# A change to a kernel

A Trainium2 kernel in Tile. Each change is traced through the code before it is run; then its result is given, and at the end why.

## The inputs

From the reference program:

~~~python
D_MODEL = 1024
BATCH = 1
SEQ = 512
DEPTH = 1
GRID_W = 64
CTX_LEN = 256
EPS = 1e-6
MLA_HEADS = 8
MLA_NOPE = 64
MLA_ROPE = 32
MLA_V_HEAD = 64
MLA_Q_LORA = 384
MLA_KV_LORA = 256
MLA_WIDTH = MLA_HEADS * MLA_V_HEAD
MLA_SCALE = (MLA_NOPE + MLA_ROPE) ** -0.5
ROPE_AXIS_DIM = MLA_ROPE // 2
ROPE_THETA = 10000.0
Q_BLOCK = 128
GLA_HEADS = 4
GLA_HEAD_K = 128
GLA_HEAD_V = 128
GLA_KEY = GLA_HEADS * GLA_HEAD_K
GLA_VALUE = GLA_HEADS * GLA_HEAD_V
GLA_QSCALE = GLA_HEAD_K ** -0.5
GATE_RANK = 16
GATE_NORM = 16.0
GLA_CHUNK = 64
D_FF = 2816
CONV_W = 3
IN_SPLITS = (MLA_Q_LORA, MLA_KV_LORA, MLA_ROPE, GLA_KEY, GLA_KEY, GLA_VALUE, GLA_VALUE, 2 * GATE_RANK, 2 * D_MODEL)
IN_COLS = sum(IN_SPLITS)
DEPTH_2 = 4
N_MIXERS = 3
N_A = (DEPTH_2 + 2) // 3
N_B = (DEPTH_2 + 1) // 3
N_C = DEPTH_2 // 3
D_RNN = 1280
A_HEADS = 16
A_HEAD_DIM = D_RNN // A_HEADS
A_CONV = 4
LRU_C = 8.0
D_SGU = D_MODEL
SGU_CHUNK = 128
SGU_GROUPS = 8
SGU_GROUP_DIM = D_SGU // SGU_GROUPS
C_CONV = 3
def setup_inputs(seed=0):
    out = dict(first_inputs(seed))
    for name, value in second_inputs(seed + 1).items():
        if name != "x":
            out[name + "_2"] = value
    return out
def setup_inputs(seed=0):
    import zlib
    import numpy as np
    out = dict(_drawn_inputs(seed))
    spreads = {}
    factors = {'b_ada': 2.752,
     'norm1_g': 3.047,
     'q_norm_g': 8.0,
     'kv_norm_g': 7.597,
     'gla_b_decay': 6.361,
     'gla_norm_g': 6.332,
     'conv_b': 39.556,
     'a_gate_a_b_2': 3.757,
     'norm2_g': 7.045}
    for name, (base, spread) in spreads.items():
        noise = np.random.default_rng([zlib.crc32(name.encode()), seed]).standard_normal(out[name].shape)
        drawn = base * np.exp(spread * noise) if base else spread * noise
        out[name] = jnp.asarray(drawn.astype(out[name].dtype))
    for name, factor in factors.items():
        out[name] = (out[name] * factor).astype(out[name].dtype)
    return out
~~~

## The kernel

This version passes the check below. Parts that the changes do not touch are left out, as marked.

~~~python
from contextlib import ExitStack
import numpy as np
import concourse.bass as bass
import concourse.tile as tile
from concourse import mybir
F32 = mybir.dt.float32
F32R = mybir.dt.float32r
AF = mybir.ActivationFunctionType
ALU = mybir.AluOpType
PSUM = bass.MemoryType.PSUM
P = 128
D = 1024
KD = D // P
T = 512
TC = 256
TA = T + TC
EPS = 1e-6
HEADS = 8
Q_LORA, KV_LORA = 384, 256
MLA_SCALE = 96 ** -0.5
GH = 4
CH = 64
GLA_QSCALE = 128 ** -0.5
GATE_NORM = 16.0
D_FF = 2816
KF = D_FF // P
D_RNN = 1280
KR = D_RNN // P
# ... lines 29 to 34 stand in the diff
    ("final_g", 8), ("norm_mix_g_2", 32), ("norm_mlp_g_2", 32), ("final_norm_g_2", 8),
    ("a_conv_w_2", 8 * KR), ("a_conv_b_2", 2 * KR), ("a_gate_a_b_2", 2 * KR), ("a_gate_x_b_2", 2 * KR),
    ("a_lambda_2", 2 * KR), ("b_norm_g_2", 8), ("c_conv_w_2", 24),
]
_OFF = {}
_n = 0
for _name, _w in _VECS:
# ... lines 42 to 47 stand in the diff
        self.uid = 0
        self.pend, self.waiting = None, []
    def pool(self, **kw):
        if kw.get("space") is not bass.MemoryType.DRAM:
            kw["reuse_waits"] = "tile"
        return self.tc.tile_pool(**kw)
    def after(self, first, then):
        self.tc.add_manual_dep(getattr(then, "ins", then), getattr(first, "ins", first).name,
                               mybir.DependencyInfo(mybir.DependencyClass.NoSync, mybir.DependencyReason.DATA),
                               reason="order on an engine")
    def v(self, name, i=0, n=1):
        o = _OFF[name] + i
        return self.vecs[:, o:o + n]
    def nm(self, s):
        self.uid += 1
        return f"{s}{self.uid}"
    def panel(self, src, n, lo_eng="dve"):
        nc = self.nc
        raw = self.wp.tile([P, PANEL], F32, tag="wraw", name=self.nm("wraw"), bufs=self.raw_bufs)
        hi = self.wp.tile([P, PANEL], F32R, tag="whi", name=self.nm("whi"), bufs=self.hl_bufs)
        lo = self.wp.tile([P, PANEL], F32R, tag="wlo", name=self.nm("wlo"), bufs=self.hl_bufs)
        nc.sync.dma_start(raw[:, :n], src)
        nc.scalar.copy(hi[:, :n], raw[:, :n])
        e = nc.vector if lo_eng == "dve" else nc.gpsimd
        e.tensor_tensor(lo[:, :n], raw[:, :n], hi[:, :n].bitcast(F32), ALU.subtract)
        return hi, lo
    def feed(self, srcs, ahead=2):
        got = []
        for i in range(len(srcs) + ahead):
            if i < len(srcs):
# ... lines 78 to 83 stand in the diff
        mm(out, wh, xl, start=False, stop=False)
        mm(out, wl, xh, start=False, stop=stop)
    def gemm(self, out, panels, xh, xl, nk, xs=slice(0, T), k0=0, start=True, stop=True, order=None):
        ks = list(order if order is not None else range(nk))
        for i, k in enumerate(ks):
            hi, lo, o = panels[k]
            self.mm3(out, hi[:, o:o + P], lo[:, o:o + P], xh[:, k0 + k, xs], xl[:, k0 + k, xs],
                     start and i == 0, stop and i == len(ks) - 1)
    def panel_k(self, src, nk, lo_eng="dve"):
        hi, lo = self.panel(src, nk * P, lo_eng)
        return [(hi, lo, k * P) for k in range(nk)]
    def group(self, ops):
        last = len(ops) - 1
        ops = [self.nc.tensor.matmul(*o, start=i == 0, stop=i == last) for i, o in enumerate(ops)]
        for i in range(1, last + 1):
            self.after(ops[0], ops[i])
            if i < last:
                self.after(ops[i], ops[last])
    def inv_rms(self, rc, ssqs, dim, pool, ps, extra=None):
        nc = self.nc
        n = len(ssqs)
        ops = [(ps[:, 2 * j:2 * j + 2], ssqs[j][i], self.ones[:, 0:2]) for i in range(len(ssqs[0])) for j in range(n)]
        self.group(ops)
        w = pool.tile([P, 2, 16], F32, tag="rms_w", name=self.nm("rmsw"), bufs=2)
        mean, t = w[:, 0, :n], w[:, 1, :n]
        nc.vector.tensor_scalar(mean, ps[:, 0:2 * n:2], 1.0 / dim, None if extra is not None else EPS, ALU.mult,
                                *([] if extra is not None else [ALU.add]))
        if extra is not None:
# ... lines 112 to 118 left out
    def spread(self, out, rc, n, pool, ps, copy=None):
# ... lines 120 to 123 left out
        nc.vector.tensor_tensor(rl, rc, rh.bitcast(F32), ALU.subtract)
        wide = lambda v: v.rearrange("p (j o) -> p j o", o=1).to_broadcast([P, n, P])
        diag = self.ident.rearrange("p (o t) -> p o t", o=1).to_broadcast([P, n, P])
        for i, part in enumerate((rh.bitcast(F32), rl)):
            dg = pool.tile([P, n, P], F32R, tag=f"rms_d{i}", name=self.nm("rmsd"), bufs=1)
            nc.vector.tensor_tensor(dg, diag, wide(part), ALU.mult)
# ... lines 130 to 133 left out
        if out is not None:
            (copy or nc.scalar.copy)(out, ps[:, :n * P])
# ... lines 136 to 141 left out
    def split(self, hi, lo, src, hi_eng="act", lo_eng="dve"):
        nc = self.nc
        if hi_eng == "act":
            nc.scalar.copy(hi, src)
        elif hi_eng == "dve":
            nc.vector.tensor_copy(hi, src)
        else:
            nc.gpsimd.tensor_copy(hi, src)
        e = nc.vector if lo_eng == "dve" else nc.gpsimd
        e.tensor_tensor(lo, src, hi.bitcast(F32), ALU.subtract)
    def sq_add(self, acc, k, last, src, pool, n, scale=1.0, eng=None, apart=False):
        nc = self.nc
        if k == 0:
            nc.scalar.activation(acc, src, AF.Square, scale=scale)
            return
        s = pool.tile([P, n], F32, tag="sq", name=self.nm("sq"), bufs=2)
        nc.scalar.activation(s, src, AF.Square, scale=scale)
        if k == last and apart:
            return s
        (nc.vector if k == last else eng or nc.gpsimd).tensor_tensor(acc, acc, s, ALU.add)
    def consts(self, pool):
        nc, A = self.nc, self.A
# ... lines 164 to 178 left out
    def ada_rest(self, pool, psp):
        nc, A = self.nc, self.A
        for j in range(2, 6):
            acc = pool.tile([P, D], F32, tag="adacc", name=self.nm("adacc"), bufs=1)
            for k in range(KD):
                raw = self.wp.tile([P, PANEL], F32, tag="wraw", name=self.nm("wraw"), bufs=self.raw_bufs)
                nc.sync.dma_start(raw, A["w_ada"][j - 2, k])
                if k == 0:
                    nc.vector.tensor_scalar(acc, raw, self.s2[:, k, 0:1], None, ALU.mult)
                else:
                    nc.vector.scalar_tensor_tensor(acc, raw, self.s2[:, k, 0:1], acc, ALU.mult, ALU.add)
# ... lines 190 to 197 left out
    def norm1(self, psp, psf, psb, evict_q, then):
        nc, A = self.nc, self.A
        with self.pool(name="n1", bufs=1) as pool:
            xa = pool.tile([P, KD, TA], F32, name="xa")
            pair = {}
            def first(k):
                raw = self.wp.tile([P, PANEL], F32, tag="wraw", name=self.nm("wraw"), bufs=self.raw_bufs)
                nc.sync.dma_start(raw[:, :640], A["w_first"][k])
                yield None
                hl = []
                for t in ("whi", "wlo"):
                    if k % 2 == 0:
                        pair[t] = self.wp.tile([P, PANEL], F32R, tag=t, name=self.nm(t), bufs=self.hl_bufs)
                    hl.append((pool.tile([P, 256], F32R, tag=t + "kv", name=self.nm(t), bufs=8),
# ... lines 212 to 220 left out
            row = self.wp.tile([P, PANEL], F32, tag="wraw", name=self.nm("row"),
                               bufs=self.raw_bufs)[:32, :].rearrange("p (q c) -> p q c", q=2)
            def ada(q):
                ps = psp.tile([P, 512], F32, tag="mm", name=self.nm("ps"))
                for h in range(2):
                    raw = pool.tile([P, 4, 512], F32, tag="adaw", name=self.nm("adaw"), bufs=4)
# ... lines 227 to 247 left out
            def fetch(p):
                raws = []
                for h in range(2):
                    raws.append(pool.tile([P, 4, 512], F32, tag="adaw", name=self.nm("adaw"), bufs=4))
                    nc.sync.dma_start(raws[h], A["w_ada01"][p, h])
                return raws
            def sums(p, i, raws):
# ... lines 255 to 269 left out
                ks = slice(2 * p, 2 * p + 2)
# ... lines 271 to 280 left out
                           psp.tile([P, 512], F32, tag="mm", name=self.nm("psr")) if a == 0 else fl)
# ... lines 282 to 310 left out
            pq = [psp.tile([P, 512], F32, tag="mm", name=self.nm("ps")) for _ in range(3)]
            for k in range(KD):
# ... lines 313 to 318 left out
                hi, lo = pans[k]
# ... lines 320 to 343 left out
            for k in range(KD):
# ... lines 345 to 352 left out
                hi, lo = pans[k]
# ... lines 354 to 366 left out
        A = self.A
# ... lines 368 to 371 left out
    def mla_prep(self, at, aq, G, Wd, stage, dr, psp, psb, pkv, qacc, feed, first, fill):
        nc, A = self.nc, self.A
# ... lines 374 to 379 left out
        got = [first]
        def panel():
            hi, lo = got.pop() if got else next(feed)
            return [(hi, lo, k * P) for k in range(KD)]
        def gk(h):
            pan = panel()
# ... lines 386 to 389 left out
        def gq(h):
            pan = panel()
            ps = psp.tile([P, 512], F32, tag="mm", name=self.nm("ps"))
# ... lines 393 to 395 left out
        def gv(js):
            ps = [psp.tile([P, 512], F32, tag="mm", name=self.nm("ps")) for _ in js]
            for h in range(4):
                hi, lo = next(feed)
                for jj, j in enumerate(js):
                    for kk in range(2):
                        k = 2 * h + kk
                        if j < 4:
                            xh, xl = self.xh[:, k, j * P:(j + 1) * P], self.xl[:, k, j * P:(j + 1) * P]
                        else:
                            o = (j - 4) * P
                            xh, xl = self.ch[:, k, o:o + P], self.cl[:, k, o:o + P]
# ... lines 408 to 412 left out
        with self.pool(name="at0", bufs=1) as a0:
# ... lines 414 to 416 left out
            for m in range(2):
                src = pkv[m][:, :TA]
# ... lines 419 to 429 left out
            self.inv_rms(rc, blocks(acc, 6), KV_LORA, a0, psp.tile([P, 512], F32, tag="mm", name=self.nm("psr")))
            self.inv_rms(rcq, blocks(qacc, 4), Q_LORA, a0, psp.tile([P, 512], F32, tag="mm", name=self.nm("psr")))
            hv, lv = next(feed)
            for j in range(6):
                ps = psp.tile([P, 512], F32, tag="mm", name=self.nm("ps"))
# ... lines 435 to 446 left out
            for p in range(4):
                ps = psb.tile([P, 1024], F32, tag="big", name=self.nm("ps"))
                pan = [(hk, lk, (2 * p + k) * P) for k in range(2)]
# ... lines 450 to 455 left out
            self.spread(rq, rcq, 4, a0, psp.tile([P, 512], F32, tag="mm", name=self.nm("psr")))
# ... lines 457 to 459 left out
        with self.pool(name="atr", bufs=1) as a0:
            pan = panel()
# ... lines 462 to 480 left out
            wdr = self.wp.tile([P, PANEL], F32, tag="wraw", name="wdr", bufs=self.raw_bufs)[:96, :]
# ... lines 482 to 484 left out
        self.at, self.psp, self.W, self.Q = aq.enter_context(self.pool(name="aq", bufs=1)), psp, {}, {}
# ... lines 486 to 496 left out
        return pool.tile([P, 512], F32, tag=tag, name=self.nm("ps"))
    def gates(self, stage, dr):
        nc, A = self.nc, self.A
        for i in range(20):
            pan = self.panel_k(A["w_in"][9 + i], KD, self.fill_lo)
# ... lines 502 to 505 left out
    def br_mla(self, stage, dr, oh, ol):
        nc, A = self.nc, self.A
        for m in range(KD):
            if m % 2 == 0:
                pan = self.panel_k(A["w_br_mla"][m // 2], 8, self.fill_lo)
# ... lines 511 to 514 left out
    def queries(self, h):
        nc, A, Kh, Kl, W = self.nc, self.A, self.Kh, self.Kl, self.W
# ... lines 517 to 520 left out
        ps = self.bank(self.psp)
        pan = [(hq, lq, (3 * odd + k) * P) for k in range(3)]
        self.gemm(ps, pan, self.qh, self.ql, 3)
        Q32 = self.at.tile([P, T], F32, tag="Q32", name=self.nm("Q32"), bufs=1)
        qt = self.at.tile([P, T], F32, tag="qt", name=self.nm("qt"), bufs=1)
# ... lines 526 to 534 left out
    def attention(self, wk, o32, psp, psb, fill):
        nc, A = self.nc, self.A
        Kh, Kl, Q, TH, PM = self.Kh, self.Kl, self.Q, {}, {}
# ... lines 538 to 553 left out
        def turn(h, qb):
            Pm = PM.pop((h, qb))
            if qb % 2 == 0:
                TH[h] = (wk.tile([P, 6, 256], F32R, tag="Th", name=self.nm("Th"), bufs=2),
# ... lines 558 to 561 left out
                pt = psp.tile([P, 512], F32, tag="mm", name=self.nm("pt"))
# ... lines 563 to 570 left out
            po = psp.tile([P, 512], F32, tag="mm", name=self.nm("po"))
# ... lines 572 to 597 left out
    def gla(self, gp, G, Wd, y32, dr, psp, psb, fill):
        nc, A = self.nc, self.A
# ... lines 600 to 610 left out
        def tl(name, n, bufs=1):
            return gp.tile([P, n], F32, tag=name, name=self.nm(name), bufs=bufs)
        for h in range(GH):
# ... lines 614 to 625 left out
            for d in range(2):
# ... lines 627 to 662 left out
                    pt = psp.tile([P, 512], F32, tag="mm", name=self.nm("pt"))
# ... lines 664 to 667 left out
                order = [4, 5, 0, 1, 2, 3] if d == 0 else [5, 4, 3, 2, 1, 0]
                prev = None
                for jj in range(0, 6, 2):
                    pu = psp.tile([P, 512], F32, tag="mm", name=self.nm("pu"))
# ... lines 672 to 688 left out
                pa = psp.tile([P, 512], F32, tag="mm", name=self.nm("pa"))
# ... lines 690 to 699 left out
            po = psp.tile([P, 512], F32, tag="mm", name=self.nm("po"))
            ops = []
# ... lines 702 to 719 left out
        self.inv_rms(rc, sqs, P, gp, psp.tile([P, 512], F32, tag="mm", name=self.nm("psr")))
        for h in range(GH):
            fill(2 if h == 0 else 1)
            ps = psp.tile([P, 512], F32, tag="mm", name=self.nm("psr"))
# ... lines 724 to 733 left out
    def merge(self, y32, dr, psp, open_x):
        nc, A = self.nc, self.A
        with self.pool(name="mg", bufs=1) as mp:
            yh = mp.tile([P, 4, T], F32R, name="yh")
            yl = mp.tile([P, 4, T], F32R, name="yl")
            mh = mp.tile([P, KD, T], F32R, name="mh")
            ml = mp.tile([P, KD, T], F32R, name="ml")
            for k in range(4):
                self.split(yh[:, k, :], yl[:, k, :], y32[:, k, :])
            gh = mp.tile([P, KD], F32, name="gh")
            nc.vector.tensor_scalar(gh, self.mods[:, 2, :], 0.5, None, ALU.mult)
            for m in range(KD):
                if m % 2 == 0:
                    pan = self.panel_k(A["w_br_gla"][m // 2], 8)
                sg = [mp.tile([P, T], F32, tag=f"sg{b}", name=self.nm("sg"), bufs=3) for b in range(3)]
# ... lines 749 to 753 left out
                ps = psp.tile([P, 512], F32, tag="mm", name=self.nm("ps"))
                self.gemm(ps, pan[4 * (m % 2):4 * (m % 2) + 4], yh, yl, 4)
# ... lines 756 to 758 left out
                self.split(mh[:, m, :], ml[:, m, :], sg[0])
                if m == 6:
                    feed = self.feed([(A["w_out"][i], D) for i in range(KD)], 1)
                    first = next(feed)
            open_x()
            for m in range(KD):
                hi, lo = first if m == 0 else next(feed)
                pan = [(hi, lo, k * P) for k in range(KD)]
                ps = psp.tile([P, 512], F32, tag="mm", name=self.nm("ps"))
                self.gemm(ps, pan, mh, ml, KD)
                xm = self.x[:, m, :]
                nc.vector.scalar_tensor_tensor(xm, ps, gh[:, m:m + 1], xm, ALU.mult, ALU.add)
                self.sq_last = self.sq_add(self.acc, m, KD - 1, xm, self.sp, T, eng=nc.vector, apart=True)
    def ffn(self, sp):
        nc, A, tc = self.nc, self.A, self.tc
        with self.pool(name="ff", bufs=1) as fp, self.pool(name="ffp", bufs=8, space=PSUM) as psp:
            hh = fp.tile([P, KF, T], F32R, name="hh")
            hl = fp.tile([P, KF, T], F32R, name="hl")
            acc = self.acc
            acc2 = self.rb
            r = self.bank(psp)
            self.rsqrt(None, (acc, self.sq_last), T, D, sp, self.bank(psp), r)
            ac = fp.tile([P, KD], F32, name="ac2")
            nc.vector.scalar_tensor_tensor(ac, self.mods[:, 4, :], 1.0, self.v("norm2_g", 0, 8), ALU.add, ALU.mult)
            for k in range(KD):
                u = fp.tile([P, T], F32, tag="u", name=self.nm("u"), bufs=2)
                sh, xh = self.mods[:, 3, k:k + 1], self.xh[:, k, :]
                nc.vector.scalar_tensor_tensor(u, self.x[:, k, :], ac[:, k:k + 1], r, ALU.mult, ALU.mult)
                nc.scalar.activation(xh, u, AF.Identity, bias=sh)
                nc.vector.scalar_tensor_tensor(self.xl[:, k, :], u, sh, xh.bitcast(F32), ALU.add, ALU.subtract)
# ... lines 789 to 791 left out
            for j in range(KF):
                pan = self.panel_k(A["w_up"][2 * j], KD, "pool" if j < 2 else "dve")
                pg = psp.tile([P, 512], F32, tag="mm", name=self.nm("ps"))
                self.gemm(pg, pan, self.xh, self.xl, KD)
                pan = self.panel_k(A["w_up"][2 * j + 1], KD, "pool" if j < 1 else "dve")
                pv = psp.tile([P, 512], F32, tag="mm", name=self.nm("ps"))
                self.gemm(pv, pan, self.xh, self.xl, KD)
                t = pads[j % 2]
                nc.scalar.copy(t[:, 1:9, 1:65], pg.rearrange("p (r c) -> p r c", c=64))
                a = fp.tile([P, T], F32, tag="cacc", name=self.nm("cacc"), bufs=2)
                av = a.rearrange("p (r c) -> p r c", c=64)
                for i in range(9):
                    src = t[:, i // 3:i // 3 + 8, i % 3:i % 3 + 64]
                    w = self.v("conv_w", i * KF + j)
                    if i == 0:
                        nc.vector.tensor_scalar(av, src, w, self.v("conv_b", j), ALU.mult, ALU.add)
                    else:
                        nc.vector.scalar_tensor_tensor(av, src, w, av, ALU.mult, ALU.add)
                nc.scalar.activation(a, a, AF.Gelu)
                nc.vector.tensor_tensor(a, a, pv, ALU.mult)
                self.split(hh[:, j, :], hl[:, j, :], a)
            fg2 = fp.tile([P, KD], F32, name="fg2")
            nc.vector.tensor_tensor(fg2, self.v("final_g", 0, 8), self.v("norm_mix_g_2", 0, 8), ALU.mult)
            for m in range(KD):
                ps = psp.tile([P, 512], F32, tag="mm", name=self.nm("ps"))
                for k0 in (0, 8, 16):
                    n = min(8, KF - k0)
                    pan = self.panel_k(A["w_down"][m, :, k0 * P:(k0 + n) * P], n)
                    self.gemm(ps, pan, hh, hl, n, k0=k0, start=k0 == 0, stop=k0 == 16)
                xm = self.x[:, m, :]
                nc.vector.scalar_tensor_tensor(xm, ps, self.mods[:, 5, m:m + 1], xm, ALU.mult, ALU.add)
                self.operand(m, fg2[:, m:m + 1])
                self.sq_add(acc, m, KD - 1, xm, sp, T)
                self.sq_add(acc2, m, KD - 1, xm, fp, T, scale=self.v("final_g", m))
        def norms(psp):
            blocks = lambda t: [[t[:, j * P:(j + 1) * P]] for j in range(4)]
            rc = sp.tile([P, 4, 4], F32, name="rcf")
            ps = [self.bank(psp) for _ in range(2)]
            self.inv_rms(rc[:, 0, :], blocks(acc), D, sp, ps[0])
            nc.vector.tensor_tensor(rc[:, 1, :], rc[:, 0, :], rc[:, 0, :], ALU.mult)
            self.inv_rms(rc[:, 2, :], blocks(acc2), D, sp, ps[1], extra=rc[:, 1, :])
            nc.vector.tensor_tensor(rc[:, 3, :], rc[:, 2, :], rc[:, 0, :], ALU.mult)
            yield 1
            self.spread(self.rb, rc[:, 3, :], 4, sp, self.bank(psp))
            r = sp.tile([P, T], F32, tag="sq", name="rfin", bufs=2)
            self.spread(r, rc[:, 0, :], 4, sp, self.bank(psp))
            for m in range(KD):
                xm = self.x[:, m, :]
                nc.vector.scalar_tensor_tensor(xm, xm, self.v("final_g", m), r, ALU.mult, ALU.mult)
        return norms
    def operand(self, m, g):
        nc = self.nc
        nc.scalar.activation(self.xh[:, m, :], self.x[:, m, :], AF.Copy, scale=g)
        nc.vector.scalar_tensor_tensor(self.xl[:, m, :], self.x[:, m, :], g, self.xh[:, m, :].bitcast(F32), ALU.mult,
                                       ALU.subtract)
    def bank(self, psp):
        return psp.tile([P, 512], F32, tag="mm", name=self.nm("ps"))
# ... lines 849 to 855 stand in the diff
    def norm(self, psp, pool):
        self.rc = pool.tile([P, 4], F32, tag="rms_c", name=self.nm("rmsc"), bufs=2)
        self.inv_rms(self.rc, [[self.acc[:, j * P:(j + 1) * P]] for j in range(4)], D, pool, self.bank(psp))
        yield 1
        self.spread(self.rb, self.rc, 4, pool, self.bank(psp))
    def norm_next(self, psp, pool):
        self.pend = self.norm(psp, pool)
    def step(self):
        if self.pend is not None and next(self.pend, 0) == 0:
            self.pend = None
            q, self.waiting = self.waiting, []
            for fn in q:
                fn()
    def when(self, fn):
        if self.pend is None:
            fn()
        else:
            self.waiting.append(fn)
    def flush(self):
# ... lines 875 to 908 stand in the diff
        nc, A, tc = self.nc, self.A, self.tc
        with self.pool(name="rg", bufs=1) as rp:
            lam = self.v("a_lambda_2", j * KR, KR)
            def sm(name):
                return rp.tile([P, KR], F32, tag=name, name=self.nm(name), bufs=1)
            e, z, z2, s, sl = sm("se"), sm("sz"), sm("sz2"), sm("ss"), sm("sl")
            nc.scalar.activation(e, lam, AF.Abs)
            nc.scalar.activation(e, e, AF.Exp, scale=-1.0)
            nc.vector.tensor_scalar(z, e, 2.0, None, ALU.add)
            nc.vector.reciprocal(z, z)
            nc.vector.tensor_tensor(z, z, e, ALU.mult)
# ... lines 920 to 937 left out
            hs = rp.tile([P, 3, T], F32R, name="hs")
# ... lines 939 to 944 left out
            gsrc = lambda g: [(gw[j, g, :, a:min(2560, a + PANEL)], min(2560, a + PANEL) - a)
                              for a in range(0, 2560, PANEL)]
            win = lambda i: (A["a_w_in"][j, i], D)
            feed = self.feed([win(KR + m) for m in range(7)] + gsrc(0) + [win(KR + m) for m in range(7, KR)]
                             + [win(0), win(1)] + gsrc(1) + [win(m) for m in range(2, KR)]
                             + [(A["a_w_out"][j, m, :, k0 * P:(k0 + 5) * P], 5 * P) for m in range(KD) for k0 in (0, 5)])
            def tile8():
                hi, lo = next(feed)
                ps = self.bank(psp)
                self.gemm(ps, [(hi, lo, k * P) for k in range(KD)], self.xh, self.xl, KD)
                return ps
            def conv(m):
                ps = tile8()
                def evict():
                    t = pads[m % 2]
                    nc.vector.tensor_tensor(t[:, 3:], ps, self.rb, ALU.mult)
                    xm = xc[:, m, :]
                    w = lambda k: self.v("a_conv_w_2", (j * 4 + k) * KR + m)
                    nc.scalar.activation(xm, t[:, 3:], AF.Identity, scale=w(3), bias=self.v("a_conv_b_2", j * KR + m))
                    for k in (2, 1, 0):
                        nc.vector.scalar_tensor_tensor(xm, t[:, k:k + T], w(k), xm, ALU.mult, ALU.add)
                    self.split(yh[:, m, :], yl[:, m, :], xm, "act", "pool")
                self.when(evict)
                self.step()
            def halo(g):
# ... lines 970 to 974 left out
                h = hs.bitcast(F32)
                for i, y in enumerate((yh, yh, yl)):
# ... lines 977 to 982 left out
            def gates(g):
                tas, idx = [], 0
                for m in range(5):
                    gm = 5 * g + m
                    for w in range(2):
                        ps = self.bank(psp)
                        if idx % 8 == 0:
                            hi, lo = next(feed)
                            mid = lambda v: v[32:64, :512].rearrange("p (i n c) -> p i n c", n=2, c=P)[:, :, 1, :]
                            nc.scalar.copy(mid(hi), mid(lo.bitcast(F32)))
                        o = (idx % 8) * P
                        idx += 2
                        near = slice(o + P, o + 2 * P)
                        self.mm3(ps, hi[:, o:o + P], lo[:, o:o + P], yh[:, gm, :], yl[:, gm, :], True, False)
                        if m % 2:
                            self.mm3(ps, hi[:, near], lo[:, near], hah[:, m // 2, :], hal[:, m // 2, :], False, True)
                        else:
                            nc.tensor.matmul(ps, hi[:96, near], hs[:96, m // 2, :], start=False, stop=True)
# ... lines 1001 to 1003 left out
                        if w == 0:
                            tas.append(tg)
# ... lines 1006 to 1008 left out
            def lru(g, tas):
                eas = []
                first = self.act_last
                for m in range(5):
# ... lines 1013 to 1015 left out
                    eas.append(ea)
                    i = nc.scalar.activation(ea, ta, AF.Exp, scale=sl2[:, gm:gm + 1], bias=sl2[:, gm:gm + 1])
                    self.after(first, i)
                    last = nc.scalar.activation(ta, ta, AF.Tanh, scale=sl[:, gm:gm + 1], bias=sl[:, gm:gm + 1])
# ... lines 1020 to 1022 left out
                for ta in tas:
                    self.act_last = nc.scalar.activation(ta, ta, AF.Sqrt, scale=-0.25)
                    self.after(last, self.act_last)
                for m in range(5):
                    ta, ea, xm = tas[m], eas[m], xc[:, 5 * g + m, :]
                    nc.vector.scalar_tensor_tensor(ta, ea, 1.0, ta, ALU.add, ALU.mult)
                    nc.vector.tensor_tensor(xm, xm, ta, ALU.mult)
                    nc.vector.tensor_tensor_scan(xm, ea, xm, 0.0, ALU.mult, ALU.add)
                    yield 1
            def steps(gen, n):
                for _ in range(n):
# ... lines 1034 to 1065 left out
            done = 1
            for m in range(4, KR):
                gate(m)
                steps(run, 1)
                for i in range(done, min(m + 1, done + 2)):
                    gelu(i)
                    done = i + 1
            for m in range(KD):
                ps = self.bank(psp)
                for k0 in (0, 5):
                    hi, lo = next(feed)
# ... lines 1077 to 1079 left out
    def sgu(self, psp, sp, g_next):
        nc, A, tc = self.nc, self.A, self.tc
        with self.pool(name="sg", bufs=1) as gp:
# ... lines 1083 to 1091 left out
            for half in range(2):
                pss = [psp.tile([P, 512], F32, tag="mm", name=self.nm("ps")) for _ in range(4)]
                for h in range(4):
                    hi, lo = self.panel(A["b_w_v"][half, :, h * PANEL:(h + 1) * PANEL], PANEL)
# ... lines 1096 to 1121 left out
            for m in range(KD):
                pan = self.panel_k(A["b_w_u"][m], KD)
                ps = psp.tile([P, 512], F32, tag="mm", name=self.nm("ps"))
# ... lines 1125 to 1128 left out
                pm = psp.tile([P, 512], F32, tag="mm", name=self.nm("ps"))
# ... lines 1130 to 1138 left out
            for m in range(KD):
                pan = self.panel_k(A["b_w_out"][m], KD)
                ps = psp.tile([P, 512], F32, tag="mm", name=self.nm("ps"))
# ... lines 1142 to 1144 left out
    def shortconv(self, psp, sp, g_next):
        nc, A, tc = self.nc, self.A, self.tc
        with self.pool(name="sc", bufs=1) as cp:
# ... lines 1148 to 1154 left out
            for m in range(KD):
                pss = []
                for w in range(3):
                    pan = self.panel_k(A["c_w_in"][3 * m + w], KD)
                    ps = psp.tile([P, 512], F32, tag="mm", name=self.nm("ps"))
                    self.gemm(ps, pan, self.xh, self.xl, KD)
                    pss.append(ps)
# ... lines 1162 to 1174 left out
                self.split(yh[:, m, :], yl[:, m, :], a)
            for m in range(KD):
                pan = self.panel_k(A["c_w_out"][m], KD)
                ps = psp.tile([P, 512], F32, tag="mm", name=self.nm("ps"))
                self.gemm(ps, pan, yh, yl, KD)
                self.residual(m, ps, g_next(m), sp)
            self.norm_next(psp, sp)
    def finish(self, pool, psp):
        nc = self.nc
        r = self.bank(psp)
        self.rsqrt(None, (self.acc, self.sq_last), T, D, self.sp, self.bank(psp), r)
# ... lines 1186 to 1189 left out
def emit(tc, A, out, only=None):
    k = K(tc, A, out)
    nc = tc.nc
    with ExitStack() as st:
        cpool = st.enter_context(k.pool(name="const", bufs=1))
        k.raw_bufs, k.hl_bufs = 3, 2
        k.consts(cpool)
        def open_sp():
            k.sp = st.enter_context(k.pool(name="sp", bufs=1, side="right"))
            k.rb = k.sp.tile([P, T], F32, name="rb")
            k.acc = k.sp.tile([P, T], F32, name="acc_x")
        xp = st.enter_context(k.pool(name="xop", bufs=1))
        k.xh = xp.tile([P, KD, T], F32R, name="xh")
        k.xl = xp.tile([P, KD, T], F32R, name="xl")
        wst = st.enter_context(ExitStack())
        k.wp = wst.enter_context(k.pool(name="wp", bufs=1))
        if only is None or "a" in only:
            with k.pool(name="pa", bufs=1) as pa, ExitStack() as sps, ExitStack() as st2:
# ... lines 1208 to 1221 left out
                Wd = pa.tile([96, D], F32R, name="Wd")
                with ExitStack() as sa:
# ... lines 1224 to 1227 left out
                    def evict_q(m, ps):
                        g = k.v("q_norm_g", m)
                        nc.scalar.activation(k.qh[:, m, :], ps, AF.Identity, scale=g)
                        nc.vector.scalar_tensor_tensor(k.ql[:, m, :], ps, g, k.qh[:, m, :].bitcast(F32), ALU.mult,
                                                       ALU.subtract)
                        sq = qacc if m == 0 else k.wp.tile([P, PANEL], F32, tag="wraw", name=k.nm("sq"),
                                                           bufs=k.raw_bufs)[:, :T]
# ... lines 1235 to 1237 left out
                    feed = k.mla_feed()
                    pkv, first = k.norm1(psp, psf, psb, evict_q, lambda: next(feed))
                    stage = hst.enter_context(k.pool(name="stg", bufs=1, side="right"))
                    at = sa.enter_context(k.pool(name="at", bufs=1))
                    rest = k.ada_rest(stage, psf)
                    k.mla_prep(at, sa, G, Wd, stage, dr, psp, psb, pkv, qacc, feed, first,
                               lambda n: [next(rest, None) for _ in range(n)])
                    for _ in rest:
# ... lines 1246 to 1249 left out
                    def fill(n):
                        while n and fills:
                            if next(fills[0], 0) == 0:
                                fills.pop(0)
# ... lines 1254 to 1262 left out
                for j in range(4):
                    k.split(oh[:, j, :], ol[:, j, :], o32[:, j, :], "act", "pool")
                k.fill_lo = "dve"
                fills.append(k.br_mla(fst, dr, oh, ol))
                with k.pool(name="gl", bufs=1) as gp:
                    k.gla(gp, G, Wd, y32, dr, psp, psb, fill)
                def open_x():
                    st2.close()
                    k.x = st.enter_context(k.pool(name="xr", bufs=1, side="right")).tile([P, KD, T], F32, name="x")
                    for m in range(0, KD, 2):
                        nc.sync.dma_start(k.x[:, m:m + 2, :], A["xa"][m:m + 2, :, :T].rearrange("k p t -> p k t"))
                    open_sp()
                k.merge(y32, dr, psp, open_x)
        else:
            k.x = cpool.tile([P, KD, T], F32, name="x")
            for m in range(KD):
                nc.gpsimd.dma_start(k.x[:, m, :], A["xa"][m, :, :T])
            open_sp()
# ... lines 1281 to 1287 stand in the diff
            if only is not None and "a" not in only:
                with k.pool(name="adap", bufs=1) as ap, k.pool(name="adaps", bufs=4, space=PSUM) as app:
                    k.silu_c(ap)
                    for _ in k.ada_rest(ap, app):
                        pass
            norms = k.ffn(sp)
        with k.pool(name="b2p", bufs=8, space=PSUM) as psp:
            if only is None or "f" in only:
                k.pend = norms(psp)
            if only is not None and "f" not in only and any(c in only for c in "0123"):
                i0 = min(int(c) for c in only if c in "0123")
                for m in range(KD):
                    k.operand(m, k.v("norm_mix_g_2", 8 * i0 + m))
                    k.sq_add(k.acc, m, KD - 1, k.x[:, m, :], sp, T)
                k.norm_next(psp, sp)
            for i in range(4):
                if only is not None and str(i) not in only:
                    continue
                gm = lambda m, i=i: k.v("norm_mlp_g_2", 8 * i + m)
                gn = (lambda m, i=i: k.v("norm_mix_g_2", 8 * (i + 1) + m)) if i < 3 else None
                if i % 3 == 0:
                    k.rglru(i // 3, psp, sp, gm)
                elif i == 1:
                    k.sgu(psp, sp, gm)
                else:
                    k.shortconv(psp, sp, gm)
                k.mlp(i, psp, sp, gn)
            k.flush()
            if only is None or "z" in only:
# ... lines 1317 to 1321 left out
def _tiles(w):
    kk, n = w.shape
    return np.ascontiguousarray(
        w.reshape(kk // P, P, n // P, P).transpose(2, 1, 0, 3)).reshape(n // P, P, kk)
def _wide(w):
    kk, n = w.shape
    return np.ascontiguousarray(w.reshape(kk // P, P, n).transpose(1, 0, 2)).reshape(P, kk // P * n)
# ... lines 1329 to 1344 left out
def layout(inp):
    a = {n: np.asarray(v) for n, v in inp.items()}
    z = lambda *s: np.zeros(s, np.float32)
    A = {}
    A["xa"] = np.ascontiguousarray(
        np.concatenate([a["x"][0].T, a["ctx"][0].T], 1)).reshape(KD, P, TA)
    vec = {n: a[n] for n, _ in _VECS}
    cols = []
    for n, w in _VECS:
        cols.append(np.ascontiguousarray(vec[n]).reshape(w, P).T)
# ... lines 1355 to 1357 left out
    A["w_ada"] = np.ascontiguousarray(wa[:, 2 * D:].reshape(KD, P, 4, D).transpose(2, 0, 1, 3))
    w01 = wa[:, :2 * D].reshape(2, 4, P, 2, D)
    A["w_ada01"] = np.stack([w01[..., 0, :512], w01[..., 1, :512]]
                            + [w01[..., o:o + 256].reshape(2, 4, P, 512) for o in (512, 768)]).transpose(0, 1, 3, 2, 4)
# ... lines 1362 to 1364 left out
    gate = gt.reshape(D, 2, KD, P).transpose(0, 2, 1, 3).reshape(D, 2 * D)
    A["w_in"] = _tiles(np.concatenate([kr, kr[:, _SWAP], gl, z(D, 32), gk, gq, gr, gate], 1))
    A["w_first"] = np.concatenate([kv, q], 1).reshape(KD, P, 640)
    A["w_gv"] = _wide(gv)
    wk = a["w_ukv"][0].reshape(KV_LORA, HEADS, 128)
    wv = np.ascontiguousarray(wk[:, :, 64:]).reshape(KV_LORA, 512)
    wn = np.ascontiguousarray(wk[:, :, :64]).reshape(KV_LORA, 512)
    A["w_ukv"] = np.stack([_wide(wv), _tiles(wn).transpose(1, 0, 2).reshape(P, 1024)])
    wq = a["w_uq"][0].reshape(Q_LORA, HEADS, 96)
# ... lines 1374 to 1376 left out
    for h in range(HEADS):
        order = (no, rp, sw) if h % 2 == 0 else (sw, rp, no)
        parts += [o[:, h, :] for o in order]
    tq = _tiles(np.concatenate(parts, 1))
    A["w_uq"] = np.ascontiguousarray(tq.reshape(4, 2, P, Q_LORA).transpose(0, 2, 1, 3)).reshape(4, P, 2 * Q_LORA)
# ... lines 1382 to 1390 left out
    A["glamask"] = np.ascontiguousarray(np.stack(
# ... lines 1392 to 1394 left out
    for n in ("w_br_mla", "w_br_gla"):
        A[n] = _tiles(a[n][0]).reshape(4, 2, P, 512).transpose(0, 2, 1, 3).reshape(4, P, 1024)
    A["w_out"] = _tiles(a["w_out"][0])
    up = a["w_up"][0]
    up = np.stack([up[:, D_FF:].reshape(D, KF, P), up[:, :D_FF].reshape(D, KF, P)], 2).reshape(D, 2 * D_FF)
    A["w_up"] = _tiles(up)
    A["w_down"] = _tiles(a["w_down"][0])
    A["a_w_in"] = np.stack([_tiles(a["a_w_in_2"][j]) for j in range(2)])
    A["a_w_out"] = np.stack([_tiles(a["a_w_out_2"][j]) for j in range(2)])
    gates = []
    for j in range(2):
        full = []
        for n in ("a_gate_a_w_2", "a_gate_x_w_2"):
            gw = a[n][j]
            for g in range(2):
# ... lines 1410 to 1412 left out
                full.append(f)
# ... lines 1414 to 1423 left out
                    tl += [f[P * m:P * m + P], near]
        gates.append(np.stack([np.concatenate(tl[20 * g:20 * g + 20], 1) for g in range(2)]))
    A["a_gates"] = np.stack(gates)
    wb = a["b_w_in_2"][0]
    A["b_w_u"] = _tiles(wb[:, :D])
    A["b_w_v"] = np.stack([_wide(wb[:, D + 512 * h:D + 512 * (h + 1)]) for h in range(2)])
    A["b_ws"] = np.ascontiguousarray(a["b_w_s_2"][0].transpose(2, 0, 1))
    A["sgumask"] = (i[:, None] <= i[None, :]).astype(np.float32)
    A["b_sb"] = np.ascontiguousarray(a["b_s_bias_2"])
    A["b_w_out"] = _tiles(a["b_w_out_2"][0])
    wc = a["c_w_in_2"][0].reshape(D, 3, KD, P)[:, [1, 2, 0]].transpose(0, 2, 1, 3).reshape(D, 3 * D)
# ... lines 1435 to 1441 stand in the diff
    import concourse.tile as _tile
    from concourse.bass_utils import run_bass_kernel_spmd as _run
    arrays = layout(inputs)
    nc = _bacc.Bacc("TRN2", target_bir_lowering=False, num_devices=1)
    aps = {n: nc.dram_tensor(f"in_{n}", v.shape, F32, kind="ExternalInput").ap() for n, v in arrays.items()}
    out = nc.dram_tensor("out_x", (KD, P, T), F32, kind="ExternalOutput").ap()
    with _tile.TileContext(nc) as tc:
        emit(tc, aps, out)
    r = _run(nc, [{f"in_{n}": v for n, v in arrays.items()}], core_ids=[0])
    got = r.results[0]["out_x"]
    return np.ascontiguousarray(got.reshape(D, T).T).reshape(1, T, D)
~~~

## The check

Each version is built for the chip and then run in the instruction-level simulator with its race detector on. The run must end, and the outputs must be finite and agree with the reference within bounds. A version can fail by a data race, a semaphore race, a deadlock, NaN or inf, wrong values, a read of memory that it has not written, or a refusal by the build. The simulator fills memory that was never written with NaN and refuses most reads of bytes that still belong to an earlier tile. Tile gives a tile its slot at its first write; tiles of one tag take their slots in the order in which the code first writes them, while other ready work may be reordered; a deadlock over slots is found when the kernel is built.

## Change 1, to the kernel above

~~~diff
--- before.py
+++ after.py
@@ -29,6 +29,9 @@
 GR = 640
 D_FF2 = 4096
 PANEL = 1024
+TH = T // 2
+EVEN_ODD = [0, 2, 4, 6, 1, 3, 5, 7]
+B11, T1, B21, B22, T3, T2, T4 = range(7)
 _VECS = [
     ("c", 8), ("c_ctx", 8), ("b_ada", 48), ("norm1_g", 8), ("q_norm_g", 3), ("kv_norm_g", 2),
     ("gla_b_decay", 8), ("gla_norm_g", 1), ("norm2_g", 8), ("conv_w", 9 * KF), ("conv_b", KF),
@@ -42,6 +45,90 @@
     _OFF[_name] = _n
     _n += _w
 NV = _n
+class Feed:
+    USES = {"1": (0, 0), "2": (0, 1), "6": (1, 0), "5": (1, 1), "7": (2, 0), "3": (2, 1), "4": (3, 0)}
+    LEFT = {0: "12", 1: "65", 2: "73"}
+    def __init__(self, k, pool, items):
+        self.k, self.pool, self.items = k, pool, items
+        self.loaded, self.read = 0, 0
+        self.chunks = []
+        for n, it in enumerate(items):
+            self.chunks += [(n, c) for c in ((0, 1, 2) if it[0] == "pair" else (0,))]
+        self.made, self.freed = 0, set()
+        self.order = [(n, s) for n, it in enumerate(items) for s in it[1:]]
+        self.raw, self.sums, self.got = {}, {}, {}
+        self.lastsum = -1
+        self.tails = [n for n, it in enumerate(items) if it[0] == "pair"]
+        self.tail_free = True
+        self.at, self.used = 0, set()
+    def pump(self):
+        k, nc = self.k, self.k.nc
+        moved = True
+        while moved:
+            moved = False
+            if self.loaded < len(self.order) and self.loaded - self.read < k.raw_bufs:
+                n, src = self.order[self.loaded]
+                t = k.wp.tile([P, PANEL], F32, tag="wraw", name=k.nm("wraw"), bufs=k.raw_bufs)
+                nc.sync.dma_start(t, src)
+                self.raw.setdefault(n, []).append(t)
+                self.loaded += 1
+                moved = True
+                continue
+            if self.made < len(self.chunks):
+                n, c = self.chunks[self.made]
+                pair = self.items[n][0] == "pair"
+                if len(self.raw.get(n, ())) == (2 if pair else 1) and (
+                        self.made < k.hl_bufs or self.made - k.hl_bufs in self.freed):
+                    if pair and c == 0:
+                        self.sum(n)
+                    src = self.raw[n][0] if c == 0 else self.sums[n][:, 2 * c - 2:2 * c, :].rearrange("p s c -> p (s c)")
+                    hi = k.wp.tile([P, PANEL], F32R, tag="whi", name=k.nm("whi"), bufs=k.hl_bufs)
+                    lo = k.wp.tile([P, PANEL], F32R, tag="wlo", name=k.nm("wlo"), bufs=k.hl_bufs)
+                    k.split(hi, lo, src)
+                    self.got[n, c] = (self.made, hi, lo)
+                    self.made += 1
+                    if not pair:
+                        self.read += 1
+                    moved = True
+                    continue
+            if self.tails and self.tail_free and self.got.get((self.tails[0], 2)):
+                n = self.tails.pop(0)
+                hi, lo = [self.pool.tile([P, 512], F32R, tag=t, name=k.nm(t), bufs=1) for t in ("thi", "tlo")]
+                k.split(hi, lo, self.raw[n][1][:, 512:])
+                self.got[n, 3] = (None, hi, lo)
+                self.tail_free = False
+                self.read += 2
+                moved = True
+    def sum(self, n):
+        k = self.k
+        t = self.sums[n] = self.pool.tile([P, 4, 512], F32, tag="ssum", name=k.nm("ssum"), bufs=1)
+        a, b = self.raw[n]
+        tt = lambda o, x, y, op: k.nc.gpsimd.tensor_tensor(t[:, o, :], x, y, op)
+        tt(1, b[:, :512], b[:, 512:], ALU.add)
+        tt(0, t[:, 1, :], a[:, :512], ALU.subtract)
+        tt(2, a[:, :512], b[:, :512], ALU.subtract)
+        tt(3, a[:, 512:], t[:, 0, :], ALU.subtract)
+    def panel(self):
+        i, hi, lo = self.got[self.at, 0]
+        return hi, lo
+    def panel_done(self):
+        self.freed.add(self.got[self.at, 0][0])
+        self.at += 1
+    def weights(self, p):
+        c, h = self.USES[p]
+        _, hi, lo = self.got[self.at, c]
+        s = slice(512 * h, 512 * h + 512)
+        return hi[:, s], lo[:, s]
+    def done(self, p):
+        self.used.add(p)
+        for c, ps in self.LEFT.items():
+            if p in ps and self.used.issuperset(ps):
+                self.freed.add(self.got[self.at, c][0])
+        if p == "4":
+            self.tail_free = True
+        if len(self.used) == 7:
+            self.used = set()
+            self.at += 1
 class K:
     def __init__(self, tc, A, out):
         self.tc, self.nc, self.A, self.out = tc, tc.nc, A, out
@@ -78,6 +165,55 @@
                 got.append(self.panel(*srcs[i]))
             if i >= ahead:
                 yield got.pop(0)
+    def quad(self, hi, lo, H, pool, part):
+        nc = self.nc
+        t = self.quad_t = pool.tile([P, 4, TH], F32, tag="qt", name=self.nm("qt"), bufs=1) if part == 0 else self.quad_t
+        sub = lambda i, a, b: nc.gpsimd.tensor_tensor(t[:, i, :], a, b, ALU.subtract)
+        if part == 0:
+            sub(0, H[:, 1, :], H[:, 0, :])
+            self.split(hi[:, B11, :], lo[:, B11, :], H[:, 0, :])
+            self.split(hi[:, T1, :], lo[:, T1, :], t[:, 0, :])
+        else:
+            sub(2, H[:, 3, :], t[:, 0, :])
+            sub(1, H[:, 3, :], H[:, 1, :])
+            sub(3, H[:, 2, :], t[:, 2, :])
+            self.split(hi[:, B21:B22 + 1, :], lo[:, B21:B22 + 1, :], H[:, 2:4, :])
+            self.split(hi[:, T3:T4 + 1, :], lo[:, T3:T4 + 1, :], t[:, 1:4, :])
+    def product(self, ps, w, ops, i, start):
+        wh, wl = w
+        mm, last = self.nc.tensor.matmul, len(ops) - 1
+        for j, (xh, xl) in enumerate(ops):
+            c = slice(j * P, (j + 1) * P)
+            mm(ps, wh[:, c], xh[:, i, :], start=start and j == 0, stop=False)
+            mm(ps, wh[:, c], xl[:, i, :], start=False, stop=False)
+            mm(ps, wl[:, c], xh[:, i, :], start=False, stop=j == last)
+    def pair(self, feed, ops, psp, pool, put, first=False):
+        nc = self.nc
+        A, E, D = [self.bank(psp)[:, :TH] for _ in range(3)]
+        u = pool.tile([P, 3, TH], F32, tag="u", name=self.nm("u"), bufs=2)
+        plan = {"1": (A, B11, True), "2": (E, B21, True), "6": (A, T2, False), "5": (D, T1, True),
+                "7": (A, T3, False), "3": (D, B22, False), "4": (A, T4, False)}
+        for p in "1526374" if first else "1265734":
+            ps, i, start = plan[p]
+            self.product(ps, feed.weights(p), ops, i, start)
+            feed.pump()
+            if p == "1":
+                nc.scalar.copy(u[:, 0, :], A)
+            elif p == "6":
+                nc.scalar.copy(u[:, 1, :], A)
+                put("u", None, u[:, 0:2, :])
+            elif p == "5":
+                nc.scalar.copy(u[:, 2, :], D)
+                put("d", None, u[:, 2, :])
+            elif p == "2":
+                put("11", E, u[:, 0, :])
+            elif p == "7":
+                put("22", A, u[:, 2, :])
+            elif p == "3":
+                put("12", D, u[:, 1, :])
+            else:
+                put("21", A, None)
+            feed.done(p)
     def mm3(self, out, wh, wl, xh, xl, start, stop):
         mm = self.nc.tensor.matmul
         mm(out, wh, xh, start=start, stop=False)
@@ -849,7 +985,8 @@
     def residual(self, m, ps, g, pool, last=False):
         nc = self.nc
         xm = self.x[:, m, :]
-        nc.vector.tensor_tensor(xm, ps, xm, ALU.add)
+        if ps is not None:
+            nc.vector.tensor_tensor(xm, ps, xm, ALU.add)
         if not last:
             self.operand(m, g)
         self.sq_last = self.sq_add(self.acc, m, KD - 1, xm, pool, T, apart=last)
@@ -875,34 +1012,45 @@
         while self.pend is not None:
             self.step()
     def mlp(self, i, psp, sp, g_next):
-        nc, A, tc = self.nc, self.A, self.tc
+        nc, A = self.nc, self.A
         with self.pool(name="ml", bufs=1) as mp:
+            w2 = lambda m, q: A["w2"][i, m, :, q * PANEL:(q + 1) * PANEL]
+            feed = Feed(self, mp, [it for q in range(4) for it in
+                                   [("panel", A["w1"][i, 8 * q + m]) for m in range(8)]
+                                   + [("pair", w2(m, q), w2(m + 1, q)) for m in range(0, 8, 2)]])
+            feed.pump()
             for q in range(4):
-                hs = []
+                ops = []
                 for m in range(8):
-                    pan = self.panel_k(A["w1"][i, 8 * q + m], KD)
-                    ps = psp.tile([P, 512], F32, tag="mm", name=self.nm("ps"))
-                    self.gemm(ps, pan, self.xh, self.xl, KD)
-                    def evict(ps=ps, hs=hs):
-                        h = mp.tile([P, T], F32, tag="h32", name=self.nm("h32"), bufs=3)
+                    hi, lo = feed.panel()
+                    ps = self.bank(psp)
+                    self.gemm(ps, [(hi, lo, k * P) for k in range(KD)], self.xh, self.xl, KD)
+                    feed.pump()
+                    def evict(ps=ps, m=m, ops=ops):
+                        if m % 2 == 0:
+                            self.H = mp.tile([P, 4, TH], F32, tag="H", name=self.nm("H"), bufs=2)
+                            ops.append([mp.tile([P, 7, TH], F32R, tag=t, name=self.nm(t), bufs=4) for t in ("hh", "hl")])
+                        h = self.H[:, 2 * (m % 2):2 * (m % 2) + 2, :].rearrange("p a t -> p (a t)")
                         nc.vector.scalar_tensor_tensor(h, ps, 0.0, self.rb, ALU.max, ALU.mult)
                         nc.scalar.activation(h, h, AF.Square)
-                        hh = mp.tile([P, T], F32R, tag="hh", name=self.nm("hh"), bufs=16)
-                        hl = mp.tile([P, T], F32R, tag="hl", name=self.nm("hl"), bufs=16)
-                        self.split(hh, hl, h)
-                        hs.append((hh, hl))
+                        self.quad(*ops[-1], self.H, mp, m % 2)
                     self.when(evict)
                     self.step()
-                for m in range(8):
-                    hi, lo = self.panel(A["w2"][i, m, :, q * PANEL:(q + 1) * PANEL], PANEL)
-                    ps = psp.tile([P, 512], F32, tag="mm", name=self.nm("ps"))
-                    for k in range(8):
-                        ks = slice(k * P, (k + 1) * P)
-                        self.mm3(ps, hi[:, ks], lo[:, ks], hs[k][0], hs[k][1], k == 0, k == 7)
-                    if q < 3:
-                        nc.vector.tensor_tensor(self.x[:, m, :], ps, self.x[:, m, :], ALU.add)
-                    else:
-                        self.residual(m, ps, g_next(m) if g_next else None, sp, last=g_next is None)
+                    feed.panel_done()
+                for m in range(0, 8, 2):
+                    x = self.x[:, m:m + 2, :].rearrange("p m (h t) -> p (m h) t", h=2)
+                    def put(what, ps, u, x=x):
+                        if what == "u":
+                            nc.gpsimd.tensor_tensor(x[:, 0:2, :], x[:, 0:2, :], u, ALU.add)
+                        elif what == "d":
+                            nc.gpsimd.tensor_tensor(x[:, 3, :], x[:, 3, :], u, ALU.add)
+                        else:
+                            n = ("11", "12", "21", "22").index(what)
+                            nc.vector.tensor_tensor(x[:, n, :], ps, x[:, n, :], ALU.add)
+                    self.pair(feed, ops, psp, mp, put, first=m == 0)
+                    if q == 3:
+                        for mm in (m, m + 1):
+                            self.residual(mm, None, g_next(mm) if g_next else None, sp, last=g_next is None)
             if g_next:
                 self.norm_next(psp, sp)
     def rglru(self, j, psp, sp, g_next):
@@ -1281,7 +1429,7 @@
             for m in range(KD):
                 k.sq_last = k.sq_add(k.acc, m, KD - 1, k.x[:, m, :], k.sp, T, apart=True)
         wst.close()
-        k.raw_bufs, k.hl_bufs = 3, 3
+        k.raw_bufs, k.hl_bufs = 4, 3
         k.wp = st.enter_context(k.pool(name="wp2", bufs=1))
         sp = k.sp
         if only is None or "f" in only:
@@ -1435,7 +1583,8 @@
     A["c_w_in"] = _tiles(wc)
     A["c_w_out"] = _tiles(a["c_w_out_2"][0])
     A["w1"] = np.stack([_tiles(a["mlp_w1_2"][j]) for j in range(4)])
-    A["w2"] = np.stack([_tiles(a["mlp_w2_2"][j]) for j in range(4)])
+    w2 = np.stack([_tiles(a["mlp_w2_2"][j]) for j in range(4)])
+    A["w2"] = w2.reshape(4, 8, P, 4, 8, P)[:, :, :, :, EVEN_ODD].reshape(w2.shape)
     return {n: np.ascontiguousarray(v) for n, v in A.items()}
 def kernel(**inputs):
     import concourse.bacc as _bacc
~~~

### Trace

1. Hunks, in order.
   - Constants `TH`, `EVEN_ODD` and the seven product indices.
   - `Feed`: tags `wraw`, `whi`, `wlo` in the weight pool; `ssum`, `thi`, `tlo` in the MLP pool.
   - `quad`, `product`, `pair`: tags `qt` and `u`, and three PSUM banks per pair.
   - `residual` accepts `ps=None`.
   - `mlp` is rewritten: tags `H` (2), `hh` and `hl` (4 each of [P,7,256]).
   - `raw_bufs` goes from 3 to 4 before `wp2` opens. This covers every later stage, `ffn` included.
   - `w2` has its eight k tiles per quarter permuted.

2. Layout. `_tiles` gives [m, p, k*128+col]. The reshape to (4,8,P,4,8,P) puts k inside a quarter on axis 4, so a panel holds k = 0,2,4,6 and then 1,3,5,7. `product` uses columns `j*P` of a 512-wide half with `ops[j]`, which comes from m=2j and 2j+1. The k tiles agree.

3. Algebra. Let A11, A12 be the halves of `a` and A21, A22 those of `b`.
   - `sum` gives t1=A21+A22, t0=t1-A11, t2=A11-A21, t3=A12-t0. Chunk 1 is (S2,S1) and chunk 2 is (S3,S4), as `USES` reads them.
   - `quad` gives t0=B12-B11, t2=B22-t0, t1=B22-B12, t3=B21-t2. `hi[:, T3:T4 + 1, :]` receives (T3,T2,T4), matching indices 4, 5, 6.
   - Bank A holds P1, then P1+P6, then +P7, then +A22(B21-T2). `x[0]` gets u0+P2, `x[1]` gets (P1+P6)+(P5+P3), `x[2]` gets the final A, and `x[3]` gets (P1+P6+P7)+P5.

   These are the four Winograd outputs. In both `"1526374"` and `"1265734"`, 1 precedes 6, 6 precedes 7, 5 precedes 3, and 4 is last. The values close.

4. PSUM. Does a later product in A overwrite? `"6"`, `"7"` and `"4"` pass `start=False`, and P1 set the bits on the same 256 columns. The Trainium skill's PSUM page says such a matmul adds where the bit is set, that `last_mm` changes nothing, and that a synchronised mid-group read is allowed. A, E and D are separate banks, so no other start clears A. GpSimd receives only SBUF tiles, among them `u`, `x`, `raw`, `t` and `H`; PSUM is read by ScalarE and VectorE, one PSUM operand each. By the bits, closed.

5. Feed, first trips. The initial `pump` loads 0..3 and makes chunks 0, 1, 2, ending at loaded=7, read=3. `panel_done` frees chunk 0 after m=0, so m=1 makes chunk 3 and m=5 makes chunk 7 (read=8, loaded=12, both raws of pairs 8 and 9). m=6 runs `sum(8)` and makes (8,0). m=7 makes (8,1). Then `p="1"` makes (8,2) and the tail, read=10. Every `weights` key exists before use.

6. Feed, middle and last. In pair 8, (9,0) is made at product 6, (9,1) at 3, (9,2) at 4. The tail of pair 9 waits for `self.tail_free = True` after 4 and is made at product 1 of the next pair, before its own product 4. `ssum` is replaced only after chunks 1 and 2 of the old pair were split. Pair 11 releases its raws at product 1; chunks 20, 21, 22 (next quarter's panels) follow at 6, 7, 4. The last quarter simply runs out of chunks. Each new `whi` follows all traced readers of the chunk three back, and at most four raws are unread. No slot cycle appears.

7. Deferred evictions. With a norm pending, m=0 queues and steps to `yield 1`; m=1 queues and the second step drains both in order. `ops` and `m` are bound as defaults, and `H` and `hh` are made at the even eviction. `qt` is rewritten only after the preceding quad's reads are traced. `residual(mm, None, ...)` follows all puts of its pair. Closed.

8. Space in `mlp`: H 8192, hh and hl 57344, qt 4096, u 6144, ssum 8192, thi and tlo 4096, together 88064 bytes. With `wp2` 40960, operands 32768 and x 16384 that is 178176, leaving more than 30 KiB for `sp` and constants. It closes.

9. The larger weight pool is also open during `ffn`. Does that stage still fit? `k.wp = st.enter_context(...)` stays open through `k.ffn(sp)`. Per-partition bytes there:
   - `hh`, `hl`: 2*22*512*4 = 90112.
   - `u` 2*2048 = 4096; `cacc` 4096; `sq` in `fp` 4096; `ac2` and `fg2` 64.
   - The two pads: `t[:, 1:9, 1:65]` with taps reaching row 10 and column 66 needs 10*66*4 = 2640 each, 5280. Their allocation is left out; the indexing gives this minimum for two separate tiles.
   - `fp` total: 107744.
   - `wp2`: 4*4096 + 3*4096 + 3*4096 = 40960. Running sum 148704.
   - `xh`, `xl`: 32768, sum 181472. `x`: 16384, sum 197856.

10. `sp` stays open too: `rb` 2048, `acc_x` 2048, `sq` 2*2048, `rms_w` 2*128 = 256, and `rms_d0` and `rms_d1`, each 4*128*4 = 2048 through `self.spread(..., 4, sp, ...)`. That is 12544, giving 210400. Small `rms_c` and `rcf` tiles come on top.

11. Constants: the widths in `_VECS` sum to 586, so `vecs` is 2344 bytes, giving 212744. `ident` is broadcast as [P,n,P] and so has 128 columns, 512 bytes at four bytes each: 213256. `mods` (6*8*4 = 192) and `ones` add more. `consts` is left out, so dtypes and further tables are not visible.

12. The Trainium skill's SBUF page gives 224 KiB active less 16 KiB descriptor scratch, about 208 KiB. The sum is a few hundred bytes beyond that before `mods`, `ones` and the small norm tiles. With `raw_bufs = 3` the same sum is 209160 and fits with about 3,700 left for those tiles, consistent with the earlier version building. The added slot of `[P, PANEL]` F32 is 4096, more than that margin. Could live ranges separate? No: `xop`, `wp2`, `ff`, `xr`, `sp` and `const` are all open in `ffn`.

13. Weighing. Algebra, the PSUM bits, feed keys and slot order close. What remains is `k.raw_bufs, k.hl_bufs = 4, 3`, which overfills SBUF in the untouched `ffn` stage rather than in the new `mlp`. It does not depend on a schedule and is met while the kernel is built. The uncertainty is the margin: a few hundred bytes to about 1.5 KiB, with the pads' and constants' allocations unseen. The expected result is a build refusal for space.

Verdict before the run: the build refuses it (chance of passing: 27 in 100).

### Result

The version was refused by the build.

~~~text
ValueError: Not enough space for pool "ff" with 105.25 kb per partition, max_allocated=0 in MemoryType.SB. There was 103.34375 kb per partition left
  Pool allocated at kernel.py:910
  line 1598, in kernel: emit(tc, aps, out)
  line 1341, in emit: with ExitStack() as st:
~~~

## Why change 1 failed

Another version passed the same check. Against the failing version:

~~~diff
--- before.py
+++ after.py
@@ -184,9 +184,9 @@
         mm, last = self.nc.tensor.matmul, len(ops) - 1
         for j, (xh, xl) in enumerate(ops):
             c = slice(j * P, (j + 1) * P)
-            mm(ps, wh[:, c], xh[:, i, :], start=start and j == 0, stop=False)
-            mm(ps, wh[:, c], xl[:, i, :], start=False, stop=False)
-            mm(ps, wl[:, c], xh[:, i, :], start=False, stop=j == last)
+            mm(ps, wh[:, c], xh[:, i, :], start=start and j == 0, stop=False, skip_group_check=not start)
+            mm(ps, wh[:, c], xl[:, i, :], start=False, stop=False, skip_group_check=not start)
+            mm(ps, wl[:, c], xh[:, i, :], start=False, stop=j == last, skip_group_check=not start)
     def pair(self, feed, ops, psp, pool, put, first=False):
         nc = self.nc
         A, E, D = [self.bank(psp)[:, :TH] for _ in range(3)]
@@ -1429,7 +1429,7 @@
             for m in range(KD):
                 k.sq_last = k.sq_add(k.acc, m, KD - 1, k.x[:, m, :], k.sp, T, apart=True)
         wst.close()
-        k.raw_bufs, k.hl_bufs = 4, 3
+        k.raw_bufs, k.hl_bufs = 3, 3
         k.wp = st.enter_context(k.pool(name="wp2", bufs=1))
         sp = k.sp
         if only is None or "f" in only:
~~~

`k.raw_bufs, k.hl_bufs = 4, 3` gives `wraw` a fourth slot in `wp2`. One slot is `[P, PANEL]` F32, 1024 × 4 = 4096 bytes per partition. `wp2` is entered on `st`, so it is still open when `k.ffn(sp)` opens pool `ff`, beside `xop`, `xr`, `sp` and `const`.

The message gives 105.25 KiB wanted, 107776 bytes, and 103.34375 KiB left, 105824 bytes: 1952 bytes short. `hh` and `hl` of `ffn` alone take 90112. The `ff` code is the same in the passing kernel, where three slots leave 4096 bytes more, 109920, so `ff` fits with 2144 to spare. The deciding rule comes from the message and the code: pools open together must fit the partition.

`k.raw_bufs, k.hl_bufs = 3, 3` cures this by returning the slot. The repair also adds `skip_group_check=not start`. By its name that bears on matmuls that reopen a finished group, as `"6"`, `"7"` and `"4"` do on `A` and `"3"` does on `D`, and not on space. No run with four slots and that flag, or with three and without it, is shown.

On a chip. The build refuses this version, so no program exists and nothing reaches a chip.

The trace in hindsight. Steps 9 to 12 decided it: `wp2` stays open through `ffn`, and the sum passes the limit. Step 13's "a few hundred bytes to about 1.5 KiB" is false; the shortfall is 1952 bytes, about 1.9 KiB. Step 9's "`fp` total: 107744" is false by 32 bytes; the message gives 107776. Rounding each 2640-byte pad up to a multiple of 32 bytes would account for the difference. The sums carried on through step 12 are low by at least the same 32 bytes. Step 11 rested on the left-out `consts` for its remaining tables. The result settles the doubt over those unseen tiles. It does not test step 4, which considered the accumulation bits but no check on groups; the repair's `skip_group_check` makes such a check likely.

To carry over. When a change raises the buffer count of a pool that stays open over later stages, add up SBUF in each of those stages, here also in the untouched `ffn`, and not only in the rewritten one.
